# A change to a kernel

A Trainium2 kernel in Tile. Each change is traced through the code before it is run; then its result is given, and at the end why.

## The inputs

From the reference program:

~~~python
D_MODEL = 2048
BATCH = 1
SEQ = 512
DEPTH = 1
DEC_BATCH = 8
DEC_SEQ = 4
PAST_LEN = 512
PAGE_SIZE = 128
POOL_WIDTH = D_MODEL // 2
POOL_WINDOWS = (2, 4, 8, 16)
POOL_GROUP = POOL_WIDTH // len(POOL_WINDOWS)
POOL_HIST = max(POOL_WINDOWS) - 1
N_HEADS = 16
HEAD_DIM = 64
N_KV_HEADS = 4
GROUP = N_HEADS // N_KV_HEADS
N_KV_SLOTS = 6
N_PAGED_SLOTS = 4
CMP_BLOCK = 32
SEL_BLOCK = 64
N_SELECT = 16
WINDOW = 512
FORCE_BONUS = 1.0e4
Q_BLOCK = 64
ATTN_SCALE = HEAD_DIM ** -0.5
N_BUCKETS = 32
MAX_DISTANCE = 128
D_FF = 5632
CONV_WIDTH = 3
N_BRANCHES = 2
EPS = 1e-6
Q_WIDTH = N_HEADS * HEAD_DIM
KV_WIDTH = N_KV_SLOTS * N_KV_HEADS * HEAD_DIM
SPLIT_SIZES = (POOL_WIDTH, Q_WIDTH, KV_WIDTH, 3 * N_HEADS, N_BRANCHES * D_MODEL)
IN_WIDTH = sum(SPLIT_SIZES)
kernel_name = 'hybrid_pool_nsa_convffn_decode_step'
~~~

The reference program's inputs, by name, type and shape:

~~~text
x_prompt: float32 [1, 512, 2048]
x_sample: float32 [8, 4, 2048]
cache_kv: float32 [1, 40, 128, 4, 4, 64]
page_table: int32 [8, 4]
state_kv_win: float32 [1, 8, 512, 2, 4, 64]
state_pool: float32 [1, 8, 15, 1024]
state_conv: float32 [1, 8, 2, 5632]
g_pre_mix: float32 [1, 2048]
w_in: float32 [1, 2048, 7728]
pe_cmp_k: float32 [1, 32, 64]
w1_cmp_k: float32 [1, 32, 64, 64]
w2_cmp_k: float32 [1, 64, 64]
pe_cmp_v: float32 [1, 32, 64]
w1_cmp_v: float32 [1, 32, 64, 64]
w2_cmp_v: float32 [1, 64, 64]
rel_bias: float32 [32, 16]
w_pool_grp: float32 [1, 4, 256, 256]
pool_scale: float32 [1, 1024]
w_pool_proj: float32 [1, 1024, 2048]
w_nsa_proj: float32 [1, 1024, 2048]
w_out: float32 [1, 2048, 2048]
g_post_mix: float32 [1, 2048]
g_pre_ffn: float32 [1, 2048]
w_up: float32 [1, 2048, 11264]
conv_w: float32 [1, 3, 5632]
conv_b: float32 [1, 5632]
w_down: float32 [1, 5632, 2048]
g_post_ffn: float32 [1, 2048]
~~~

## The kernel

This version passes the check below. Parts that the changes do not touch are left out, as marked.

~~~python
import math
from contextlib import ExitStack
import numpy as np
import concourse.bacc as bacc
import concourse.bass as bass
import concourse.tile as tile
from concourse import bass_utils, mybir
from concourse.bass import ds
from concourse._compat import with_exitstack
F32 = mybir.dt.float32
F32R = mybir.dt.float32r
I32 = mybir.dt.int32
AF = mybir.ActivationFunctionType
OP = mybir.AluOpType
AX = mybir.AxisListType
PSUM = bass.MemoryType.PSUM
DRAM = bass.MemoryType.DRAM
P = 128
D = 2048
KT = D // P
SEQ = 512
NB = 8
NS = 4
TOK = SEQ + NB * NS
H2 = TOK // 2
NH = 16
PAST = 512
PAGE = 128
NPG = PAST // PAGE
DFF = 5632
FT = DFF // P
EPS = 1e-6
NEG = -1.0e30
LSTRIP = 384
WINDOWS = (2, 4, 8, 16)
CHUNKS = [(0, 4), (4, 12), (12, 20), (20, 28), (28, 36), (36, 40), (40, 44)]
KH = KT // 2
M_KV, M_Q, M_NG, M_GA, M_GB, M_POOL = 0, 12, 20, 21, 37, 53
GATES = [(M_GA + i // 2) if i % 2 == 0 else (M_GB + i // 2) for i in range(32)]
BOTH = (0, 1)
NSPLIT = 8
WX0, WX1 = 6, 30
def kinner(mat, m, kts=None, halves=BOTH):
    kts = list(range(KT) if kts is None else kts)
    return [(tuple((mat, k, m) for k in kts[i:i + 8]), halves) for i in range(0, len(kts), 8)]
def kouter(mat, ms):
    return [(tuple((mat, k + i, m) for i in range(2) for m in ms), BOTH) for k in range(0, KT, 2)]
def grp(gs):
    return [(tuple(("grp%d" % g, k, m) for g in gs for m in range(2) for k in range(2)), BOTH)]
def plan():
# ... lines 51 to 69 left out
    for h in BOTH:
        for m in range(KT - NSPLIT, KT):
            u += kinner("out", m, halves=(h,))
    for j in range(0, FT, 2):
        u += [(quad(i, q), (0,)) for q in (0, 1) for i in (j, j + 1)]
    for j in range(FT):
        u += [(quad(j, q), (0,)) for q in ("s2", "s1", "s3", 3, "s4")]
    for a, b in CHUNKS:
# ... lines 78 to 80 left out
        else:
            for hs in (BOTH,) if b < FT else ((0,), (1,)):
                for m in range(0, KT, 2):
                    u += [(tuple(("dn", k, m + i) for i in range(2) for k in range(a, b)), hs)]
    return u
def quad(j, q):
    if isinstance(q, str):
        return tuple((q, k, j) for k in range(KH))
    return tuple(("up", q % 2 * KH + k, (FT if q < 2 else 0) + j) for k in range(KH))
def computed(b):
    return b[0][0][0] == "s"
def stored(units):
    return [b for b, _ in units if not computed(b)] + [quad(j, 2) for j in range(FT)]
def offsets(units):
    at, n = {}, 0
    for b in stored(units):
        if b not in at:
            at[b] = n
            n += len(b) * P * P
    return at, n
def bucket(dist):
    n = np.maximum(dist, 0)
    nf = np.maximum(n, 1).astype(np.float32)
    large = 16 + (np.log(nf / np.float32(16)) / np.float32(math.log(8.0)) * np.float32(16)).astype(np.int32)
    large = np.minimum(large, 31)
    return np.where(n < 16, n, large)
def onehot(dist):
    flat = dist.reshape(-1)
    o = np.zeros((33, flat.size), np.float32)
    b = bucket(flat)
    ok = flat >= 0
    idx = np.arange(flat.size)
    o[b[ok], idx[ok]] += 1.0
    o[31, idx[ok]] -= 1.0
    o[32, idx[~ok]] = 1.0
    return o
# ... lines 117 to 137 left out
MISC = (("c_id", P), ("c_bd", P), ("c_hm", 48), ("c_wm", 4), ("c_val", 1), ("c_cnt", 64), ("peX", 32),
        ("psc", 8))
class Weights:
    RAW, PARTS = 3, 3
    def __init__(self, nc, pool, dram, units):
        self.nc, self.pool, self.dram, self.units = nc, pool, dram, units
        self.i = self.nd = self.ns = 0
        self.raw, self.done = {}, {}
        self.ahead, self.depth = 1, 1
        self.off, _ = offsets(units)
        self.kept, self.again = {}, {}
        self.given, self.hooks = set(), {}
        self.whole = False
    def width(self, i):
        return len(self.units[i][0]) * P
    def load(self, n):
        while self.nd < min(n, len(self.units)):
            if self.nd in self.again or self.nd in self.given:
                self.nd += 1
                continue
            i = self.nd
            t = self.pool.tile([P, 1024], F32, name=f"wr{i}", tag="wraw", bufs=self.RAW)
            self.fetch(t, self.units[i][0])
            self.raw[i] = t
            self.nd += 1
    def fetch(self, t, blocks):
        w, o = len(blocks) * P, self.off[blocks]
        self.nc.sync.dma_start(t[:, :w], self.dram[o:o + P * w].rearrange("(p c) -> p c", c=w))
    def split(self, i, part):
        if i in self.again:
# ... lines 168 to 175 left out
        elif part == 0:
            self.load(i + 1)
            self.done[i] = (self.pool.tile([P, 1024], F32R, name=f"wh{i}", tag="whi", bufs=self.PARTS),
                            self.pool.tile([P, 1024], F32R, name=f"wl{i}", tag="wlo", bufs=self.PARTS))
        hi, lo = self.done[i]
        w = self.width(i)
        c = slice(0, w // 2) if part < 2 else slice(w // 2, w)
        raw = self.raw[i]
        if self.whole:
            c = slice(0, w)
        if self.whole and part in (1, 2):
            return
        if part % 2 == 0:
            self.nc.scalar.copy(hi[:, c], raw[:, c])
        else:
            self.nc.vector.tensor_tensor(lo[:, c], raw[:, c], hi.bitcast(F32)[:, c], OP.subtract)
        if part == 3:
            del self.raw[i]
            self.ns = i + 1
    def finish(self, i):
        while self.ns <= i:
            for part in range(4):
                self.split(self.ns, part)
    def get(self):
        i = self.i
        self.i += 1
        self.finish(i)
        for f in self.hooks.pop(i, ()):
            f()
        self.load(i + 1 + self.depth)
        return self.units[i] + self.done.pop(i)
    def progress(self, n, total):
        j = self.i - 1 + self.ahead
        if j >= len(self.units) or (j < self.ns):
            return
        at = [max(1, total // 8), 3 * total // 8, total // 2, 3 * total // 4]
        if n in at:
            part = at.index(n)
            if part == 0:
                self.finish(j - 1)
            self.split(j, part)
            if part == 3:
                self.load(self.i + 1 + self.depth)
@with_exitstack
def layer(ctx: ExitStack, tc: tile.TileContext, a: dict):
# ... lines 221 to 223 left out
    V, S, G, T = nc.vector, nc.scalar, nc.gpsimd, nc.tensor
    def pool(name, side=None, space=None, bufs=1):
        kw = dict(name=name, bufs=bufs)
        if side:
            kw["side"] = side
        if space:
            kw["space"] = space
        es = ExitStack()
        p = es.enter_context(tc.tile_pool(**kw))
        return p, es
# ... lines 234 to 237 left out
    psp, ps_es = pool("ps", space=PSUM)
    ws = Weights(nc, wp, a["wst"], plan())
    gains = cp.tile([P, 4, KT], F32, name="gains")
    r1 = cp.tile([P, TOK], F32, name="r1")
    ones = cp.tile([P, P], F32, name="ones")
    eps = cp.tile([P, 1], F32, name="eps")
    G.memset(ones, 1.0 / D)
    G.memset(eps, EPS)
    sg_d = dr.tile([32, P, TOK], F32, name="sg_d")
    strip_d = dr.tile([NH, P * LSTRIP], F32, name="strip_d")
    h1_d = dr.tile([P, KT, TOK], F32, name="h1_d")
    stash_d = dr.tile([FT, P, TOK], F32, name="stash_d")
    act_d = dr.tile([FT, P, TOK], F32, name="act_d")
    HS = (slice(0, H2), slice(H2, TOK))
    def split_of(hi, lo):
        return lambda mat, k, h: (hi[:, k, HS[h]], lo[:, k, HS[h]])
    bg = {"gen": None, "credit": 0.0, "rate": 0.0}
    deferred = []
    def tick(x=1.0):
        for d in deferred:
            d[0] -= x
        while deferred and deferred[0][0] <= 0:
            deferred.pop(0)[1]()
        if bg["gen"] is None:
            return
        bg["credit"] += bg["rate"] * x
        while bg["credit"] >= 1.0 and bg["gen"] is not None:
            bg["credit"] -= 1.0
            if next(bg["gen"], "end") == "end":
                bg["gen"] = None
    def drain():
        while bg["gen"] is not None:
            if next(bg["gen"], "end") == "end":
                bg["gen"] = None
        while deferred:
            deferred.pop(0)[1]()
    def later(n, fn):
        deferred.append([n, fn])
    def unit(psof, X, first, last, done=None, byk=False, skip=False):
        blocks, halves, hi, lo = ws.get()
        if byk:
            order = [(n, h) for n in range(len(blocks)) for h in halves]
        else:
            order, n = [], 0
            while n < len(blocks):
                e = n
                while e < len(blocks) and blocks[e][::2] == blocks[n][::2]:
                    e += 1
                order += [(j, h) for h in halves for j in range(n, e)]
                n = e
        for i, (n, h) in enumerate(order):
            mat, k, m = blocks[n]
            xh, xl = X(mat, k, h)
            ps = psof(mat, m)[h]
            wh, wl = hi[:, n * P:(n + 1) * P], lo[:, n * P:(n + 1) * P]
            T.matmul(ps, wh, xh, start=first(k), stop=False, skip_group_check=skip)
            T.matmul(ps, wh, xl, start=False, stop=False, skip_group_check=skip)
            T.matmul(ps, wl, xh, start=False, stop=last(k), skip_group_check=skip)
            ws.progress(i + 1, len(order))
            if done and last(k):
                done(m, h)
            tick(0.5)
    def pair(name, k):
        tag, n = (("g", 2), ("tr", 2), ("qk", 3))[k % 3]
        return [psp.tile([P, 512], F32, name=f"{name}_{h}", tag=tag, bufs=n)[:, :H2] for h in range(2)]
    def bank(name, k, h):
        t = psp.tile([P, 512], F32, name=name, tag=("g", "g", "tr", "tr")[k % 4], bufs=2)[:, :H2]
        return [t, None] if h == 0 else [None, t]
    def full(mat, m, ps, X, done=None):
        for _ in range(2):
            unit(lambda *_: ps, X, lambda k: k == 0, lambda k: k == KT - 1, done)
    def norm_factor(accums, out, name, refine=None):
        n = out.shape[-1]
        p = psp.tile([P, 512], F32, name=name, tag="o", bufs=1)[:, :n]
        for i, x in enumerate(accums):
            T.matmul(p, ones, x, start=(i == 0), stop=(i == len(accums) - 1))
        S.activation(out, p, AF.Sqrt, bias=eps)
# ... lines 315 to 323 left out
    uh = up.tile([P, KT, TOK], F32R, name="uh")
    ul = up.tile([P, KT, TOK], F32R, name="ul")
    U = split_of(uh, ul)
    qzp, qz_es = pool("qz", "right")
    qz = qzp.tile([P, 8, TOK], F32, name="qz")
    kzp, kz_es = pool("kz", "right")
    kz = kzp.tile([P, 4, TOK], F32, name="kz")
    VN = kzp.tile([P, 2, 4, 256], F32, name="VN")
    kcblk = kzp.tile([P, 2, 32], F32, name="kcblk")
    vcrep = kzp.tile([P, 2, P], F32, name="vcrep")
    gT = kzp.tile([P, 4, 48], F32, name="gT")
    cst = kzp.tile([P, NH, 28], F32, name="cst")
    s2p, s2_es = pool("s2", "right")
    knew = s2p.tile([P, 2, 64], F32, name="knew")
    vnew = s2p.tile([64, 256], F32, name="vnew")
    kcS = s2p.tile([P, 2, P], F32, name="kcS")
    vcS = s2p.tile([P, 256], F32, name="vcS")
    gTs = s2p.tile([32, 48], F32, name="gTs")
    ngz = s2p.tile([P, TOK], F32, name="ngz")
    strip_s = s2p.tile([P, 132], F32, name="strip_s")
    t1p, t1_es = pool("t1", "right")
    cz = t1p.tile([P, 4, TOK], F32, name="cz")
    vz = t1p.tile([P, 4, TOK], F32, name="vz")
# ... lines 347 to 349 left out
    acc = xp.tile([P, TOK], F32, name="acc")
    tmpn = xp.tile([P, H2], F32, name="tmpn")
    tmps = xp.tile([P, H2], F32, name="tmps")
    xt = {}
    def load_x(k):
        xt[k] = xp.tile([P, TOK], F32, name=f"x{k}", tag="x", bufs=6)
        nc.sync.dma_start(xt[k], a["xT"][:, k, :])
    def split_x(k):
        g = gains[:, 0, k:k + 1]
        S.activation(uh[:, k, :], xt[k], AF.Copy, bias=0.0, scale=g)
        V.scalar_tensor_tensor(ul[:, k, :], xt[k], g, uh.bitcast(F32)[:, k, :], OP.mult, OP.subtract)
    def square_x(k):
        if k == 0:
            S.activation(acc, xt[k], AF.Square)
        else:
            sq = xp.tile([P, TOK], F32, name=f"sq{k}", tag="sq", bufs=3)
            S.activation(sq, xt[k], AF.Square)
            G.tensor_tensor(acc, acc, sq, OP.add)
    const_tiles = {}
    def load_consts():
        misc = cp.tile([P, sum(w for _, w in MISC)], F32, name="misc")
        S.dma_start(misc, a["misc"])
        c0 = 0
        for n, w in MISC:
            const_tiles[n] = misc[:, c0:c0 + w]
            c0 += w
        for n, shp, dt_ in (("c_sel", [32, 4 * P], F32), ("ptab", [1, NB * NPG], I32)):
            const_tiles[n] = cp.tile(shp, dt_, name=n)
            S.dma_start(const_tiles[n], a[n])
    psA = {k: pair(f"st{k}", k) for k in range(3)}
    warm = psp.tile([P, 512], F32, name="warm", tag="o", bufs=1)
# ... lines 381 to 411 left out
    def dest_kv(m):
        slot, pr = m // 2, m % 2
        if slot < 2:
            return cz[:, slot * 2 + pr, :]
        if slot in (2, 4):
            return kz[:, (slot - 2) + pr, :]
        return vz[:, (slot - 3) + pr, :]
    def out_kv(m):
        if m < 8:
            nc.sync.dma_start(a["kvT"][m], dest_kv(m))
        else:
            nc.sync.dma_start(a["winT"][m - 8], dest_kv(m)[:, :SEQ])
    def evac_in(m, ps, h):
        sl = HS[h]
        if m < M_Q:
            V.tensor_tensor(dest_kv(m)[:, sl], ps[h], r1[:, sl], OP.mult)
            if h == 1:
                later(5, lambda: out_kv(m))
                ready["kv"] = m + 1
        elif m < M_NG:
            V.scalar_tensor_tensor(qz[:, m - M_Q, sl], ps[h], 0.125, r1[:, sl], OP.mult, OP.mult)
        else:
            V.tensor_tensor(ngz[:48, sl], ps[h][:48], r1[:48, sl], OP.mult)
            ready["ng"] = h == 1
    ready = {"kv": 0, "ng": False}
    def first_evac():
        for m in range(3):
            for h in range(2):
                evac_in(m, psA[m], h)
    xp_es.close()
    def wait(n):
        for _ in range(n):
            yield
    def bias_stage():
        bp, bes = pool("bias", "right")
        tb = bp.tile([33, NH], F32, name="tb")
        S.dma_start(tb[0:32, :], a["relb"])
        V.memset(tb[32:33, :], NEG)
        oh = cp.tile([P, TOK], F32, name="oh", tag="gz", bufs=2)[:33, :LSTRIP]
        S.dma_start(oh, a["c_oh"])
        def load_ohc(j):
            t = bp.tile([33, 4 * P], F32, name=f"ohc{j}", tag="ohc", bufs=1)
            S.dma_start(t, a["c_ohc"][:, j * P:(j + 4) * P])
            return t
        ohc = load_ohc(0)
        yield from wait(16)
        p = psp.tile([P, 512], F32, name="psb", tag="tr", bufs=2)
        T.matmul(p[:NH, :LSTRIP], tb, oh, start=True, stop=True)
        sb = cp.tile([P, TOK], F32, name="sb", tag="gz", bufs=2)[:NH, :LSTRIP]
# ... lines 461 to 467 left out
        pc = psp.tile([P, 512], F32, name="pscb", tag="tr", bufs=2)
# ... lines 469 to 481 left out
    def page(eng, i):
        return eng.value_load(const_tiles["ptab"][0:1, i:i + 1], min_val=0, max_val=a["cache"].shape[0] - 1)
    def compress_stage():
        wpool, wes = pool("cw", "right")
        w1s = [wpool.tile([P, 16, 64], F32, name=f"w1_{kv}") for kv in range(2)]
        w2s = [wpool.tile([P, P], F32, name=f"w2_{kv}") for kv in range(2)]
        rep = wpool.tile([P, 2, P], F32, name="rep")
# ... lines 489 to 496 left out
        def gather(kv, pr):
            X = wpool.tile([P, (NB + 1) * NPG + 1, 2, 64], F32, name=f"X{kv}{pr}", tag="X", bufs=1)
            c0 = (kv * 2 + pr) * P
            for b in range(NB):
                for g in range(NPG):
                    pg = page(G, b * NPG + g)
                    G.dma_start(X[:, b * NPG + g].rearrange("p r c -> p (r c)"),
                                a["cache"][ds(pg, 1)].rearrange("o p c -> p (o c)")[:, c0:c0 + P])
            return X
        X = gather(0, 0)
        yield from bias_stage()
        yield from wait(WX0)
        for kv in range(2):
            w1, w2 = w1s[kv], w2s[kv]
            peX = const_tiles["peX"]
            for pr in range(2):
                hid = wpool.tile([P, 144], F32, name=f"hid{kv}{pr}", tag="hid", bufs=2)
# ... lines 514 to 525 left out
                ps = psp.tile([P, 512], F32, name=f"cps{kv}{pr}", tag="o", bufs=1)
                XV = X.rearrange("p s r (n l) -> p s r n l", l=16)
# ... lines 528 to 535 left out
                if nx < 4:
                    X = gather(nx // 2, nx % 2)
                peb = wpool.tile([P, 1], F32, name=f"peb{kv}{pr}", tag="peb", bufs=2)
# ... lines 539 to 541 left out
                p2 = psp.tile([P, 512], F32, name=f"cp2{kv}{pr}", tag="tr", bufs=2)
# ... lines 543 to 548 left out
                else:
# ... lines 550 to 556 left out
                    p3 = psp.tile([P, 512], F32, name=f"cp3{pr}", tag="tr", bufs=2)
# ... lines 558 to 561 left out
    def natural_stage():
# ... lines 563 to 565 left out
        vt = np_.tile([P, 2, 64], F32, name="vt")
# ... lines 567 to 570 left out
        for s in range(2):
            for pr in range(2):
                p = psp.tile([P, 512], F32, name=f"vn{s}{pr}", tag="tr", bufs=2)
# ... lines 574 to 577 left out
        for pr in range(2):
            p = psp.tile([P, 512], F32, name=f"vw{pr}", tag="tr", bufs=2)
# ... lines 580 to 583 left out
    def gate_stage():
# ... lines 585 to 591 left out
        p = psp.tile([P, 512], F32, name="gtp", tag="tr", bufs=2)
# ... lines 593 to 596 left out
        p = psp.tile([P, 512], F32, name="gtp2", tag="tr", bufs=2)
# ... lines 598 to 601 left out
    def sample_stage():
        sp, ses = pool("smp", "right")
        def load_k(gi):
            ks = sp.tile([P, 2, 2, 512], F32, name=f"ks{gi}", tag="ks", bufs=1)
            kw = sp.tile([P, 2, 2, 512], F32, name=f"kw{gi}", tag="kw", bufs=1)
            nc.sync.dma_start(kw, a["kwT"][2 * gi:2 * gi + 2].rearrange("b p r k -> p b r k"))
            for b2 in range(2):
                for g in range(NPG):
                    pg = page(G, (gi * 2 + b2) * NPG + g)
                    src = a["cache"][ds(pg, 1)].rearrange("o p c -> p (o c)")
                    G.dma_start(ks[:, b2, :, g * PAGE:(g + 1) * PAGE], src[:, 512:768].rearrange("p (r k) -> p r k", r=2))
            return ks, kw
        def load_v(gi):
            vs = sp.tile([P, 2, 4, 256], F32, name=f"vs{gi}", tag="vs", bufs=1)
            vw = sp.tile([P, 2, 4, 256], F32, name=f"vw{gi}", tag="vw", bufs=1)
            nc.sync.dma_start(vw, a["vw"][2 * gi:2 * gi + 2].rearrange("b p t c -> p b t c"))
            for b2 in range(2):
                for g in range(NPG):
                    pg = page(G, (2 * gi + b2) * NPG + g)
                    src = a["cache"][ds(pg, 1)].rearrange("o p c -> p (o c)")
                    G.dma_start(vs[:, b2, g, :], src[:, 768:1024])
            return vs, vw
        def keep_k(gi, kw):
            for b2 in range(2):
                nc.sync.dma_start(a["okT"][2 * gi + b2][:, :, 0:508], kw[:, b2, :, 4:512])
        def keep_v(gi, vw):
            for b2 in range(2):
                b = 2 * gi + b2
                nc.sync.dma_start(a["ov"][b, 124:508].rearrange("(t p) c -> p t c", p=P), vw[:, b2, 1:4, :])
                nc.sync.dma_start(a["ov"][b, 0:124], vw[4:128, b2, 0, :])
        qS = sp.tile([P, NB, 2, 32], F32, name="qS")
        gS = sp.tile([P, 4, 3], F32, name="gS")
        bias = sp.tile([P, 4, 192], F32, name="biasS")
# ... lines 635 to 659 left out
        for gi in range(4):
            p = psp.tile([P, 512], F32, name=f"gs{gi}", tag="tr", bufs=2)
            T.matmul(p[:, :48], const_tiles["c_sel"][:, gi * P:(gi + 1) * P], gTs, start=True, stop=True)
            tmp = sp.tile([P, 48], F32, name=f"gst{gi}", tag="gst", bufs=2)
# ... lines 664 to 672 left out
        for gi in range(4):
            (ks, kw), (vs, vw) = nk, nv
            pA = [psp.tile([P, 512], F32, name=f"sA{gi}{i}", tag="qk", bufs=3) for i in range(2)]
            pC = psp.tile([P, 512], F32, name=f"sC{gi}", tag="o", bufs=1)
# ... lines 677 to 697 left out
            m = sp.tile([P, 16], F32, name=f"m{gi}", tag="m", bufs=2)
# ... lines 699 to 706 left out
            pt = sp.tile([P, 1216], F32, name=f"p{gi}", tag="p", bufs=1)
# ... lines 708 to 723 left out
            pT = sp.tile([P, 10, P], F32, name=f"pT{gi}", tag="pT", bufs=1)
            segs = [(0, 128), (128, 128), (256, 128), (384, 128), (576, 128), (704, 128), (832, 128), (960, 128), (1088, 128), (512, 64)]
            for s0 in (0, 4, 8):
                p = psp.tile([P, 512], F32, name=f"sT{gi}{s0}", tag="tr", bufs=2)
# ... lines 728 to 738 left out
            po = psp.tile([P, 512], F32, name=f"so{gi}", tag="o", bufs=1)
# ... lines 740 to 759 left out
            om = sp.tile([P, P], F32, name=f"om{gi}", tag="om", bufs=1)
# ... lines 761 to 763 left out
            p = psp.tile([P, 512], F32, name=f"oT{gi}", tag="tr", bufs=2)
# ... lines 765 to 773 left out
    def prompt_stage():
        pp, pes = pool("prm", "right")
        vstrip = strip_d[:, 127:127 + P * 383].rearrange("h (p c) -> h p c", c=383)
        for pr in range(2):
            hh, ll = {}, {}
            for br in range(2):
                h_ = hh[br] = pp.tile([P, 2, 512], F32R, name=f"hh{pr}{br}", tag=f"hh{br}", bufs=1)
                l_ = ll[br] = pp.tile([P, 2, 512], F32R, name=f"ll{pr}{br}", tag=f"ll{br}", bufs=1)
# ... lines 782 to 790 left out
            def prep(g):
                t = pr * 4 + g
                s_ = pp.tile([P, 2, 512], F32R, name=f"qs{t}", tag="qs", bufs=2)
# ... lines 794 to 801 left out
                b_ = pp.tile([P, 2, 256], F32, name=f"bs{t}", tag="bs", bufs=2)
                nc.sync.dma_start(b_, vstrip[2 * t:2 * t + 2, :, 0:256].rearrange("h p c -> p h c"))
                strips[g] = b_
            pc = psp.tile([P, 512], F32, name=f"pc{pr}", tag="tr", bufs=2)
# ... lines 806 to 810 left out
            sc = pp.tile([P, 4, 8, 16], F32, name=f"sc{pr}", tag="sc", bufs=1)
            sm = pp.tile([P, 3, 4, 8], F32, name=f"sm{pr}", tag="sm", bufs=1)
# ... lines 813 to 833 left out
            pct = psp.tile([P, 512], F32, name=f"pct{pr}", tag="tr", bufs=2)
            for qt in range(4):
                T.transpose(pct[:, qt * P:(qt + 1) * P], sc[:, qt].rearrange("p h n -> p (h n)"), ident)
            PcT = pp.tile([P, 512], F32, name=f"PcT{pr}", tag="PcT", bufs=1)
            S.copy(PcT, pct)
            yield
            def qk(i):
# ... lines 841 to 843 left out
                m = pp.tile([P, 6], F32, name=f"mm{pr}{i}", tag="mm", bufs=4)
                ps = []
                for par in range(2):
                    p = psp.tile([P, 512], F32, name=f"qk{pr}{i}{par}", tag="qk", bufs=3)
# ... lines 848 to 854 left out
            def soft(i):
                n = (units[i][2] + 1) * P
                ps, _, m = st[i]
                pt = pp.tile([P, 2, 512], F32, name=f"pt{pr}{i}", tag="pt", bufs=3)
                for par in range(2):
                    S.activation(pt[:, par, :n], ps[par][:, :n], AF.Exp, bias=m[:, par:par + 1], accum_out=m[:, 2 + par:3 + par])
                st[i][0] = pt
            def scale(i):
                g, br, qt = units[i]
                n = (qt + 1) * P
                pt, _, m = st[i]
                V.reciprocal(m[:, 2:4], m[:, 2:4])
                t = pr * 4 + g
                V.tensor_tensor(m[:, 4:6], m[:, 2:4], gT[:, qt, (br + 1) * 16 + 2 * t:(br + 1) * 16 + 2 * t + 2], OP.mult)
                for par in range(2):
                    V.tensor_scalar(pt[:, par, :n], pt[:, par, :n], m[:, 4 + par:5 + par], None, OP.mult)
            def tr(i, par):
                g, br, qt = units[i]
                n = (qt + 1) * P
                p = psp.tile([P, 512], F32, name=f"tr{pr}{i}{par}", tag="tr", bufs=2)
                for kt in range(qt + 1):
                    T.transpose(p[:, kt * P:(kt + 1) * P], st[i][0][:, par, kt * P:(kt + 1) * P], ident)
                o = pp.tile([P, 512], F32, name=f"pT{pr}{i}{par}", tag=f"pT{par}", bufs=2)
                if par == 0:
                    S.copy(o[:, :n], p[:, :n])
                else:
                    V.tensor_copy(o[:, :n], p[:, :n])
                st[i][1].append(o)
            def pv(i):
                g, br, qt = units[i]
                t = pr * 4 + g
                if br == 0 and qt == 0:
                    oacc[g] = psp.tile([P, 512], F32, name=f"oa{t}", tag="o", bufs=1)
# ... lines 888 to 922 left out
    def background():
        yield from compress_stage()
        yield from natural_stage()
        t1_es.close()
        yield from sample_stage()
        s2_es.close()
        yield from prompt_stage()
# ... lines 930 to 932 left out
    for m in range(3, 21):
        ps = pair(f"in{m}", 0) if m > 3 else [psp.tile([P, 512], F32, name=f"in3_{h}", tag=t, bufs=n)[:, :H2]
# ... lines 935 to 937 left out
    def gate_tile(i, ps, h):
        if h == 0:
            gz[i] = cp.tile([P, TOK], F32, name=f"gz{i}", tag="gz", bufs=2)
        z = gz[i]
        V.tensor_tensor(z[:, HS[h]], ps[h], r1[:, HS[h]], OP.mult)
        def rest():
            S.activation(z[:, HS[h]], z[:, HS[h]], AF.Tanh, scale=0.5)
            if h == 1:
                nc.sync.dma_start(sg_d[i], gz.pop(i))
        later(1.5, rest)
    bg["rate"] = 1.0
# ... lines 949 to 954 left out
    Ah = ap_.tile([P, 8, TOK], F32R, name="Ah")
    Al = ap_.tile([P, 8, TOK], F32R, name="Al")
    mp, mp_es = pool("mix", "right")
    pooled = {}
    XE = 15 + SEQ + NB * 19
    px = {}
    def mix(m, ps, h):
        if h == 0:
            x = px[m] = mp.tile([P, XE], F32, name=f"px{m}", tag="px", bufs=2)
            G.memset(x[:, 0:15], 0.0)
            V.tensor_tensor(x[:, 15:15 + H2], ps[0], r1[:, :H2], OP.mult)
            return
        g = m // 2
# ... lines 968 to 970 left out
        S.dma_start(xs[:, :, 0:15], a["sp"][:, m])
        V.tensor_tensor(x[:, 15 + H2:15 + SEQ], ps[1][:, :SEQ - H2], r1[:, H2:SEQ], OP.mult)
        V.tensor_tensor(xs[:, :, 15:19], ps[1][:, SEQ - H2:H2].rearrange("p (b k) -> p b k", k=4),
                        r1[:, SEQ:].rearrange("p (b k) -> p b k", k=4), OP.mult)
        nc.sync.dma_start(a["poolo"][m, :, 0:15], x[:, SEQ:SEQ + 15])
        nc.sync.dma_start(a["poolo"][m, :, 15:].rearrange("p (b k) -> p b k", k=15), xs[:, :, 4:19])
        cur = x
        sh = 1
        while sh < w:
            n = mp.tile([P, XE], F32, name=f"s{m}_{sh}", tag="s", bufs=2)
# ... lines 981 to 984 left out
        if m % 2 == 0:
            pooled[g] = (mp.tile([P, 2, TOK], F32R, name=f"plh{g}", tag="plh", bufs=3),
                         mp.tile([P, 2, TOK], F32R, name=f"pll{g}", tag="pll", bufs=3))
        later(13, lambda: mix_end(m, x, xs, cur))
    def mix_end(m, x, xs, cur):
        g = m // 2
        w = WINDOWS[g]
        o = mp.tile([P, TOK], F32, name=f"pl{m}", tag="pl", bufs=2)
# ... lines 993 to 996 left out
        V.scalar_tensor_tensor(o[:, SEQ:].rearrange("p (b k) -> p b k", k=4), cs[:, :, 15:19], 1.0 / w, xs[:, :, 15:19],
                               OP.mult, OP.subtract)
        ph, pl_ = pooled[g]
        S.copy(ph[:, m % 2, :], o)
        V.tensor_tensor(pl_[:, m % 2, :], o, ph.bitcast(F32)[:, m % 2, :], OP.subtract)
    def grp_unit(gs):
        pss, cur = {}, [None]
        def psof(mat, m):
            if (mat, m) not in pss:
                pss[mat, m] = pair(f"{mat}_{m}", len(pss) + 2)
            cur[0] = mat
            return pss[mat, m]
        def X(mat, k, h):
            ph, pl_ = pooled[int(mat[3:])]
            return ph[:, k, HS[h]], pl_[:, k, HS[h]]
        def done(m, h):
            o = int(cur[0][3:]) * 2 + m
            ps = pss[cur[0], m]
            sc_ = const_tiles["psc"][:, o:o + 1]
            S.activation(Ah[:, o, HS[h]], ps[h], AF.Copy, bias=0.0, scale=sc_)
            V.scalar_tensor_tensor(Al[:, o, HS[h]], ps[h], sc_, Ah.bitcast(F32)[:, o, HS[h]], OP.mult, OP.subtract)
# ... lines 1018 to 1031 left out
    mh = mgp.tile([P, KT, TOK], F32R, name="mh")
    ml = mgp.tile([P, KT, TOK], F32R, name="ml")
    op_, op_es = pool("osplit", "left")
    oh_ = op_.tile([P, 8, TOK], F32R, name="oh_")
    ol_ = op_.tile([P, 8, TOK], F32R, name="ol_")
    gp_, gp_es = pool("gload", "right")
    def split_o(t):
        S.copy(oh_[:, t, :], qz[:, t, :])
        V.tensor_tensor(ol_[:, t, :], qz[:, t, :], oh_.bitcast(F32)[:, t, :], OP.subtract)
    for t in range(8):
        later(1 + t * 1.9, lambda t=t: split_o(t))
    def load_gate(m):
        ga = cp.tile([P, TOK], F32, name=f"ga{m}", tag="gz", bufs=2)
        gb = gp_.tile([P, TOK], F32, name=f"gb{m}", tag="gb", bufs=2)
        S.dma_start(ga, sg_d[2 * m])
        S.dma_start(gb, sg_d[2 * m + 1])
        return ga, gb
    AX_, OX = split_of(Ah, Al), split_of(oh_, ol_)
    def merge(m, ga, gb):
        V.tensor_tensor(ga, ga, gb, OP.add)
        S.activation(mh[:, m, :], ga, AF.Copy, bias=0.0, scale=0.5)
        V.scalar_tensor_tensor(ml[:, m, :], ga, 0.5, mh.bitcast(F32)[:, m, :], OP.mult, OP.subtract)
# ... lines 1054 to 1074 left out
    vh0, vl0 = [v0p.tile([P, KT, H2], F32R, name=n) for n in ("vh0", "vl0")]
    mop, mo_es = pool("mo", "right")
    mo = mop.tile([P, KT, TOK], F32, name="mo")
    hp_, hp_es = pool("h1", "right")
    acc2 = hp_.tile([P, TOK], F32, name="acc2")
    acc3 = hp_.tile([P, TOK], F32, name="acc3")
    r2 = r1
    rm = hp_.tile([P, TOK], F32, name="rm")
    MX = split_of(mh, ml)
    def add_square(accum, src, first, pl_, name, tag="sq", bufs=2):
        if first:
            S.activation(accum, src, AF.Square)
        else:
            sq = pl_.tile([P, src.shape[-1]], F32, name=name, tag=tag, bufs=bufs)
            S.activation(sq, src, AF.Square)
            G.tensor_tensor(accum, accum, sq, OP.add)
    def h1_chain(h):
        sl = HS[h]
        xr, sq = {}, {}
        def load(k):
            xr[k] = hp_.tile([P, H2], F32, name=f"xr{h}_{k}", tag="xr", bufs=4)
            nc.sync.dma_start(xr[k], a["xT"][:, k, sl])
        for k in range(3):
            load(k)
# ... lines 1099 to 1101 left out
        for k in range(KT + 2):
# ... lines 1103 to 1108 left out
            if 1 <= k <= KT:
                j = k - 1
                t = mo[:, j, sl]
                sq[j] = acc3[:, sl] if j == 0 else hp_.tile([P, H2], F32, name=f"sqh{h}_{j}", tag="sqh", bufs=3)
                S.activation(sq[j], t, AF.Square)
                nc.sync.dma_start(h1_d[:, j, sl], t)
            if k > 2:
                G.tensor_tensor(acc3[:, sl], acc3[:, sl], sq.pop(k - 2), OP.add)
# ... lines 1117 to 1120 left out
        for k in range(KT + 1):
# ... lines 1122 to 1124 left out
            if h == 0:
                if k < KT:
                    S.copy(vh0[:, k, :], t)
                if k:
                    V.tensor_tensor(vl0[:, k - 1, :], mo[:, k - 1, sl], vh0.bitcast(F32)[:, k - 1, :], OP.subtract)
            yield
    forms = {}
    def form_stage():
# ... lines 1133 to 1135 left out
        for n in ("b22", "t1", "t2", "t3", "t4"):
            forms[n] = [tp.tile([P, KH, H2], F32R, name=n + p) for p in "hl"]
        def lo(n, i, t):
            V.tensor_tensor(forms[n][1][:, i, :], t, forms[n][0].bitcast(F32)[:, i, :], OP.subtract)
        for i in range(KH):
            b11, b12, b21, b22 = [mo[:, k, HS[h]] for k in (i, KH + i) for h in BOTH]
            hi = lambda n, t: S.copy(forms[n][0][:, i, :], t)
            V.tensor_tensor(b11, b12, b11, OP.subtract)
            hi("b22", b22)
# ... lines 1145 to 1156 left out
            yield
            hi("t4", b21)
            lo("t2", i, b22)
            yield
            lo("t4", i, b21)
            yield
        mo_es.close()
        ffn["fw"], ffn["fw_es"] = pool("quarters", "left")
    def mo_evac(m, ps, h):
        V.tensor_copy(mo[:, m, HS[h]], ps[h])
        add_square(acc2[:, HS[h]], mo[:, m, HS[h]], m == 0, hp_, f"sqm{m}_{h}")
    for m in range(KT - NSPLIT):
        ps = pair(f"wo{m}", m % 3)
        full("out", m, ps, MX, lambda m, h: mo_evac(m, ps, h))
    ws.whole = True
    for h in range(2):
        for m in range(KT - NSPLIT, KT):
# ... lines 1174 to 1178 left out
    mg_es.close()
    raws, ffn = {}, {}
    first_sum = ws.i + 2 * FT
    fs, fs_es = pool("fstart", "left")
    cw = fs.tile([P, FT, 4], F32, name="cw")
    S.dma_start(cw, a["cw"])
    ch = fs.tile([P, FT, NB, 2], F32, name="ch")
    S.dma_start(ch, a["sc"])
    co = fs.tile([P, FT, 18], F32, name="co")
    edge = fs.tile([P, FT, 2], F32, name="edge")
    def quarter(j, q, bufs=1):
        t = raws[j, q] = ffn["fw"].tile([P, 1024], F32, name=f"wq{q}_{j}", tag=f"q{q}", bufs=bufs)
        ws.fetch(t, quad(j, q))
    def weight_sum(j, n, x, y, op):
        t = raws[j, n] = ffn["fw"].tile([P, 1024], F32, name=f"w{n}_{j}", tag="sum", bufs=3)
        V.tensor_tensor(t, raws[j, x], raws[j, y], op)
    def hook(i, f):
        ws.hooks.setdefault(i, []).append(f)
    def give(j, b):
        def fetch():
            quarter(j, 2)
            quarter(j, 0)
        def fetch_last():
            quarter(j, 3, 2)
            ws.raw[b + 3] = raws[j, 3]
        def s1():
            weight_sum(j, "s1", 2, 3, OP.add)
            ws.raw[b + 1] = raws[j, "s1"]
        def s2():
            weight_sum(j, "s2", "s1", 0, OP.subtract)
            ws.raw[b] = raws[j, "s2"]
            quarter(j, 1)
        def s3():
            weight_sum(j, "s3", 0, 2, OP.subtract)
            ws.raw[b + 2] = raws[j, "s3"]
        def s4():
            weight_sum(j, "s4", 1, "s2", OP.subtract)
            ws.raw[b + 4] = raws[j, "s4"]
        for x, f in ((-6, fetch_last), (-5, fetch), (-3, s1), (-2, s2), (-1, s3), (1, s4)):
            hook(b + x, f)
        ws.given.update(range(b, b + 5))
    for j in range(FT):
        give(j, first_sum + 5 * j)
    bg["gen"], bg["rate"], bg["credit"] = form_stage(), 0.4, 1.0
    VX = lambda mat, k, h: (vh0[:, k, :], vl0[:, k, :])
    def first_conv(j, ps, st):
        c = st[:, HS[1]]
        S.activation(c, ps, AF.Identity, bias=cw[:, j, 3:4], scale=cw[:, j, 2:3])
        S.copy(edge[:, j, :], ps[:, H2 - 2:])
        def rest():
            V.scalar_tensor_tensor(c[:, 1:], ps[:, :H2 - 1], cw[:, j, 1:2], c[:, 1:], OP.mult, OP.add)
            V.scalar_tensor_tensor(c[:, 2:], ps[:, :H2 - 2], cw[:, j, 0:1], c[:, 2:], OP.mult, OP.add)
            S.activation(c, c, AF.Gelu_apprx_tanh)
        later(1, rest)
        later(3, lambda: nc.sync.dma_start(stash_d[j], st))
    for j in range(0, FT, 2):
        pa = [psp.tile([P, 512], F32, name=f"p1_{i}", tag=t, bufs=2)[:, :H2] for i, t in ((j, "g"), (j + 1, "tr"))]
        st = {}
        for q in range(2):
            for i in range(2):
                unit(lambda *_: [pa[i]], VX, lambda k: k == 0, lambda k: k % KH == KH - 1, skip=True)
                if q == 0:
                    st[i] = cp.tile([P, TOK], F32, name=f"st{j + i}", tag="gz", bufs=2)
                    S.copy(st[i][:, HS[0]], pa[i])
                else:
                    first_conv(j + i, pa[i], st[i])
    drain()
    v0_es.close()
    GE = 2 + SEQ - H2 + NB * 6
    gw, gw_es = pool("gate", "right")
    ge, stash = {}, {}
    def prefetch(j):
        stash[j] = cp.tile([P, TOK], F32, name=f"sl{j}", tag="gz", bufs=2)
        nc.sync.dma_start(stash[j], stash_d[j])
        g = ge[j] = gw.tile([P, GE], F32, name=f"ge{j}", tag="ge", bufs=2)
        S.copy(g[:, 0:2], edge[:, j, :])
        S.copy(g[:, 2 + SEQ - H2:].rearrange("p (b k) -> p b k", k=6)[:, :, 0:2], ch[:, j])
    def conv(j, val):
        g = ge.pop(j)
        o = SEQ - H2
        gs = g[:, 2 + o:].rearrange("p (b k) -> p b k", k=6)
        c = gw.tile([P, GE], F32, name=f"cv{j}", tag="cv", bufs=2)
        n = GE - 2
        def first():
            S.activation(c[:, :n], g[:, :n], AF.Identity, bias=cw[:, j, 3:4], scale=cw[:, j, 0:1])
            S.copy(co[:, j, 0:2], g[:, o:o + 2])
            S.copy(co[:, j, 2:].rearrange("p (b k) -> p b k", k=2), gs[:, :, 4:6])
        def rest():
            V.scalar_tensor_tensor(c[:, :n], g[:, 1:n + 1], cw[:, j, 1:2], c[:, :n], OP.mult, OP.add)
            V.scalar_tensor_tensor(c[:, :n], g[:, 2:n + 2], cw[:, j, 2:3], c[:, :n], OP.mult, OP.add)
            S.activation(c[:, :n], c[:, :n], AF.Gelu_apprx_tanh)
        def last():
            V.tensor_tensor(val[:, :o], val[:, :o], c[:, :o], OP.mult)
            V.tensor_tensor(val[:, o:].rearrange("p (b k) -> p b k", k=4),
                            val[:, o:].rearrange("p (b k) -> p b k", k=4),
                            c[:, 2 + o:].rearrange("p (b k) -> p b k", k=6)[:, :, 0:4], OP.mult)
            nc.sync.dma_start(act_d[j][:, HS[1]], val)
        later(0.4, first)
        later(1.6, rest)
        later(4.6, last)
    act = {}
    ap0, ap0_es = pool("act0", "right")
    def act_prep(j, pl_, tag, n):
        i = j % 2
        if i == 0:
            act[j] = [pl_.tile([P, 2, TOK], F32R, name=f"{t}{j}", tag=tag + t, bufs=n) for t in "hl"]
        else:
            act[j] = act[j - 1]
        raw = gw.tile([P, TOK], F32, name=f"ar{j}", tag="ar", bufs=2)
        nc.sync.dma_start(raw, act_d[j])
        yield
        yield
        hi, lo = act[j]
        S.copy(hi[:, i, :], raw)
        yield
        V.tensor_tensor(lo[:, i, :], raw, hi.bitcast(F32)[:, i, :], OP.subtract)
        yield
    def preps(c0, c1, pl_, tag, n):
        for j in range(c0, c1):
            yield from act_prep(j, pl_, tag, n)
    prefetch(0)
    for j in range(FT):
        pa, ph = [psp.tile([P, 512], F32, name=f"u{t}{j}", tag=t, bufs=2)[:, :H2] for t in ("g", "tr")]
        def product(ps, form, start):
            xh, xl = forms[form]
            unit(lambda *_: [ps], lambda mat, k, h: (xh[:, k % KH, :], xl[:, k % KH, :]),
                 lambda k: start and k % KH == 0, lambda k: k % KH == KH - 1, skip=True)
        st, g = stash.pop(j), ge[j]
        u = gw.tile([P, TOK], F32, name=f"us{j}", tag="us", bufs=2)
        u2, u3 = u[:, HS[0]], u[:, HS[1]]
        val = gw.tile([P, H2], F32, name=f"val{j}", tag="val", bufs=2)
        a1 = gw.tile([P, H2], F32, name=f"act{j}", tag="act", bufs=2)
        T.matmul(pa, ident, st[:, HS[0]], start=True, stop=False, skip_group_check=True)
        product(pa, "t2", False)
        S.copy(u2, pa)
        product(ph, "t1", True)
        product(pa, "t3", False)
        S.copy(u3, pa)
        V.tensor_tensor(val, u3, ph, OP.add)
        product(pa, "t4", False)
        V.tensor_tensor(a1, st[:, HS[1]], pa, OP.mult)
        nc.sync.dma_start(act_d[j][:, HS[0]], a1)
        if j + 1 < FT:
            prefetch(j + 1)
        product(ph, "b22", False)
        V.tensor_tensor(g[:, 2:2 + SEQ - H2], u2[:, :SEQ - H2], ph[:, :SEQ - H2], OP.add)
        V.tensor_tensor(g[:, 2 + SEQ - H2:].rearrange("p (b k) -> p b k", k=6)[:, :, 2:6],
                        u2[:, SEQ - H2:].rearrange("p (b k) -> p b k", k=4),
                        ph[:, SEQ - H2:].rearrange("p (b k) -> p b k", k=4), OP.add)
        conv(j, val)
        if j == FT - 4:
            bg["gen"], bg["rate"], bg["credit"] = preps(*CHUNKS[0], ap0, "a0", 2), 0.3, 1.0
    drain()
    nc.sync.dma_start(a["convo"], co)
    ws.whole = False
    ffn["fw_es"].close()
    forms["es"].close()
    fs_es.close()
    yp, y_es = pool("y", "left")
    y = yp.tile([P, KT, TOK], F32, name="y")
    adp, ad_es = pool("acts", "left")
    cnt = [0]
    def nextpair(name):
        cnt[0] += 1
        return pair(name, cnt[0] % 3)
    sqf, hr = {}, {}
    def residual(h, i):
        tl = adp.tile([P, 2, TOK], F32R, name=f"hr{h}_{i}", tag="a" + "hl"[h], bufs=8)
        v = tl.bitcast(F32).rearrange("p k c -> p (k c)").rearrange("p (k c) -> p k c", k=4)
        nc.sync.dma_start(v, h1_d[:, 4 * i:4 * i + 4, HS[h]])
        hr[h, i] = v
    def final(h):
# ... lines 1351 to 1356 left out
        for k in range(KT):
            t = y[:, k, sl]
            E = G if h == 1 and k % 3 == 2 else V
# ... lines 1360 to 1363 left out
            E = G if h == 0 and k % 3 == 2 else E
            E.tensor_tensor(t, t, hr[h, k // 4][:, k % 4, :], OP.add)
            if k % 2:
                nc.sync.dma_start(a["yT"][:, k - 1:k + 1, sl], y[:, k - 1:k + 1, sl])
            yield
    DX = lambda mat, k, h: (act[k][0][:, k % 2, HS[h]], act[k][1][:, k % 2, HS[h]])
    for ci, (c0, c1) in enumerate(CHUNKS):
        first, last = (lambda k: k == c0), (lambda k: k == c1 - 1)
        if ci + 1 < len(CHUNKS):
            bg["gen"], bg["rate"], bg["credit"] = preps(*CHUNKS[ci + 1], adp, "a", 8), 0.6 if ci == 0 else 0.3, 1.0
            def done(m, h):
                if ci == 0:
                    S.copy(y[:, m, HS[h]], pss[m][h])
                else:
                    V.tensor_tensor(y[:, m, HS[h]], y[:, m, HS[h]], pss[m][h], OP.add)
# ... lines 1379 to 1387 left out
        accf = cp.tile([P, TOK], F32, name="accf", tag="gz", bufs=2)
        rf = cp.tile([P, TOK], F32, name="rf", tag="gz", bufs=2)
        for n in range(2, 8):
            i = ws.i + n
            ws.kept[i] = tuple(kp.tile([P, 1024], F32R, name=f"k{t}{n}") for t in "hl")
            ws.again[i + 8] = i
        for h in range(2):
            for m0 in range(0, KT, 2):
                pss = {m: bank(f"dn{h}_{m}", m, h) for m in (m0, m0 + 1)}
                def done(m, h):
                    V.tensor_tensor(y[:, m, HS[h]], y[:, m, HS[h]], pss[m][h], OP.add)
                    yh = y[:, m, HS[h]]
                    if m == 0:
                        S.activation(accf[:, HS[h]], yh, AF.Square)
                    else:
                        q = sqf[h, m] = kp.tile([P, H2], F32, name=f"sqf{m}_{h}", tag="sqf", bufs=4)
                        S.activation(q, yh, AF.Square)
                        if m < KT - 2:
                            G.tensor_tensor(accf[:, HS[h]], accf[:, HS[h]], q, OP.add)
                    if h == 1 and m < KT - 3:
                        S.activation(yh, yh, AF.Copy, bias=0.0, scale=gains[:, 3, m:m + 1])
# ... lines 1409 to 1424 left out
def host_inputs(i):
# ... lines 1426 to 1442 left out
    for b, at in off.items():
# ... lines 1444 to 1466 left out
    o["sp"] = np.ascontiguousarray(f["state_pool"][0].reshape(NB, 15, 8, P).transpose(3, 2, 0, 1))
    o["sc"] = np.ascontiguousarray(f["state_conv"][0].reshape(NB, 2, FT, P).transpose(3, 2, 0, 1))
    o["misc"] = np.ascontiguousarray(np.concatenate([o.pop(n) for n, _ in MISC], 1))
    cwb = np.concatenate([f["conv_w"][0], f["conv_b"]], 0)
    o["cw"] = np.ascontiguousarray(cwb.reshape(4, FT, P).transpose(2, 1, 0))
    return o
OUTS = {"yT": (P, KT, TOK), "kvT": (8, P, TOK), "winT": (4, P, SEQ), "okT": (NB, P, 2, 512), "ov": (NB, 512, 256),
        "poolo": (8, P, 135), "convo": (P, FT, 18)}
def build(ins, run=None):
    nc = bacc.Bacc("TRN2", target_bir_lowering=False, num_devices=1)
    aps = {n: nc.dram_tensor(n, v.shape, mybir.dt.from_np(v.dtype), kind="ExternalInput").ap() for n, v in ins.items()}
    for n, s in OUTS.items():
        aps[n] = nc.dram_tensor(n, s, F32, kind="ExternalOutput").ap()
    with tile.TileContext(nc) as tc:
        layer(tc, aps)
    return nc
# ... lines 1483 to 1500 left out
def kernel(**inputs):
    ins = host_inputs(inputs)
    nc = build(ins)
    res = bass_utils.run_bass_kernel_spmd(nc, [ins], core_ids=[0])
    r = res.results[0]
    return finish({n: np.asarray(r[n]).reshape(s) for n, s in OUTS.items()})
~~~

## The check

Each version is built for the chip and then run in the instruction-level simulator with its race detector on. The run must end, and the outputs must be finite and agree with the reference within bounds. A version can fail by a data race, a semaphore race, a deadlock, NaN or inf, wrong values, a read of memory that it has not written, or a refusal by the build. The simulator fills memory that was never written with NaN and refuses most reads of bytes that still belong to an earlier tile. Tile gives a tile its slot at its first write; tiles of one tag take their slots in the order in which the code first writes them, while other ready work may be reordered; a deadlock over slots is found when the kernel is built.

## Change 1, to the kernel above

~~~diff
--- before.py
+++ after.py
@@ -73,7 +73,7 @@
     for j in range(0, FT, 2):
         u += [(quad(i, q), (0,)) for q in (0, 1) for i in (j, j + 1)]
     for j in range(FT):
-        u += [(quad(j, q), (0,)) for q in ("s2", "s1", "s3", 3, "s4")]
+        u += [(quad(j, q), (0,)) for q in ("s2", "s1", "s3", "s4", 3)]
     for a, b in CHUNKS:
         if b - a == 8:
             for m in range(KT):
@@ -1200,21 +1200,21 @@
             quarter(j, 0)
         def fetch_last():
             quarter(j, 3, 2)
-            ws.raw[b + 3] = raws[j, 3]
+            ws.raw[b + 4] = raws[j, 3]
         def s1():
+            quarter(j, 1)
             weight_sum(j, "s1", 2, 3, OP.add)
             ws.raw[b + 1] = raws[j, "s1"]
         def s2():
             weight_sum(j, "s2", "s1", 0, OP.subtract)
             ws.raw[b] = raws[j, "s2"]
-            quarter(j, 1)
         def s3():
             weight_sum(j, "s3", 0, 2, OP.subtract)
             ws.raw[b + 2] = raws[j, "s3"]
         def s4():
             weight_sum(j, "s4", 1, "s2", OP.subtract)
-            ws.raw[b + 4] = raws[j, "s4"]
-        for x, f in ((-6, fetch_last), (-5, fetch), (-3, s1), (-2, s2), (-1, s3), (1, s4)):
+            ws.raw[b + 3] = raws[j, "s4"]
+        for x, f in ((-6, fetch_last), (-5, fetch), (-3, s1), (-2, s2), (-1, s3), (0, s4)):
             hook(b + x, f)
         ws.given.update(range(b, b + 5))
     for j in range(FT):
@@ -1250,7 +1250,7 @@
     def prefetch(j):
         stash[j] = cp.tile([P, TOK], F32, name=f"sl{j}", tag="gz", bufs=2)
         nc.sync.dma_start(stash[j], stash_d[j])
-        g = ge[j] = gw.tile([P, GE], F32, name=f"ge{j}", tag="ge", bufs=2)
+        g = ge[j] = gw.tile([P, GE], F32, name=f"ge{j}", tag="ge", bufs=3)
         S.copy(g[:, 0:2], edge[:, j, :])
         S.copy(g[:, 2 + SEQ - H2:].rearrange("p (b k) -> p b k", k=6)[:, :, 0:2], ch[:, j])
     def conv(j, val):
@@ -1304,28 +1304,27 @@
             unit(lambda *_: [ps], lambda mat, k, h: (xh[:, k % KH, :], xl[:, k % KH, :]),
                  lambda k: start and k % KH == 0, lambda k: k % KH == KH - 1, skip=True)
         st, g = stash.pop(j), ge[j]
-        u = gw.tile([P, TOK], F32, name=f"us{j}", tag="us", bufs=2)
-        u2, u3 = u[:, HS[0]], u[:, HS[1]]
+        u2 = gw.tile([P, H2], F32, name=f"us{j}", tag="us", bufs=2)
         val = gw.tile([P, H2], F32, name=f"val{j}", tag="val", bufs=2)
         a1 = gw.tile([P, H2], F32, name=f"act{j}", tag="act", bufs=2)
+        if j + 1 < FT:
+            prefetch(j + 1)
         T.matmul(pa, ident, st[:, HS[0]], start=True, stop=False, skip_group_check=True)
         product(pa, "t2", False)
         S.copy(u2, pa)
         product(ph, "t1", True)
+        S.copy(val, ph)
         product(pa, "t3", False)
-        S.copy(u3, pa)
-        V.tensor_tensor(val, u3, ph, OP.add)
-        product(pa, "t4", False)
-        V.tensor_tensor(a1, st[:, HS[1]], pa, OP.mult)
-        nc.sync.dma_start(act_d[j][:, HS[0]], a1)
-        if j + 1 < FT:
-            prefetch(j + 1)
+        V.tensor_tensor(val, val, pa, OP.add)
         product(ph, "b22", False)
         V.tensor_tensor(g[:, 2:2 + SEQ - H2], u2[:, :SEQ - H2], ph[:, :SEQ - H2], OP.add)
         V.tensor_tensor(g[:, 2 + SEQ - H2:].rearrange("p (b k) -> p b k", k=6)[:, :, 2:6],
                         u2[:, SEQ - H2:].rearrange("p (b k) -> p b k", k=4),
                         ph[:, SEQ - H2:].rearrange("p (b k) -> p b k", k=4), OP.add)
         conv(j, val)
+        product(pa, "t4", False)
+        V.tensor_tensor(a1, st[:, HS[1]], pa, OP.mult)
+        nc.sync.dma_start(act_d[j][:, HS[0]], a1)
         if j == FT - 4:
             bg["gen"], bg["rate"], bg["credit"] = preps(*CHUNKS[0], ap0, "a0", 2), 0.3, 1.0
     drain()
~~~

### Trace

1. Hunks in order.
 - `plan`: the five units per `j` go from `s2, s1, s3, 3, s4` to `s2, s1, s3, s4, 3`.
 - `give`: `ws.raw[b+3]` and `ws.raw[b+4]` swap owners. `quarter(j, 1)` moves from the hook at b-2 to b-3 (tag `q1`, 1 slot). `s4` moves from b+1 to b (tag `sum`, 3 slots).
 - `prefetch`: tag `ge` goes from 2 to 3 slots.
 - Main loop: `us` shrinks from [P, TOK] to [P, H2], `prefetch(j + 1)` moves to the top (tags `gz`, `ge`), `u3` goes, `S.copy(val, ph)` is added, and `t4` with `a1` follows `b22` and `conv`.

2. Do units and products still match? `unit` takes the next unit through `ws.get()`, so call order decides. Old pairs were t2/s2, t1/s1, t3/s3, t4/quarter 3, b22/s4. New calls run t2, t1, t3, b22, t4 against s2, s1, s3, s4, 3. Each form keeps its weight. `raw[b+3] = raws[j, "s4"]` and `raw[b+4] = raws[j, 3]` agree with that plan. `quad(j,3)` has k = 8..15, and `k % KH` gives 0..7 for operand and stop. `offsets` drops computed units, so the relative order of stored blocks is unchanged.

3. Is each raw entry set before its split? With `ahead` = 2 (set in lines left out), unit i is split during unit i-2, after the hooks of i-2. raw[b] is set at b-2 and split in b-2; raw[b+1] at b-3, split in b-1; raw[b+2] at b-1, split in b; raw[b+3] at b, split in b+1; raw[b+4] at b-6, split in b+2. All are set in time. Part of `split` is left out, but the dictionary lookup is printed. For j = 0, b = `first_sum`, preceded by 88 first-phase units, so the earliest hook b-6 belongs to that phase, and `quarter(0,1)` comes after it.

4. Quarter slots.
 - `q1`: `quarter(j,1)` at b-3 needs `s4(j-1)`, whose hook is at b-5; earlier in code.
 - `q0`: `quarter(j+1,0)` at hook b follows its readers s2 (b-2) and s3 (b-1).
 - `q2`: its readers are s1 and s3, both before hook b.
 - `q3`, 2 slots: `quarter(j+2,3)` at b+4 needs the split of unit b+4, which `finish(i)` completes before the hooks of that same `get`.
 At hook b-1 the list order is s3(j), then fetch_last(j+1); at b it is s4(j), then fetch(j+1). The s4 operands quarter 1 (written from b-3) and s2 (from b-2) exist. These close.

5. Tag `sum`, 3 slots, four tiles per j. At hook b the slots hold s1 (unit b+1, already split in b-1), s2 (read by s4 itself) and s3 (unit b+2, not yet split). Previously s4 came at b+1, after s1 had been split. Now s4 can take only the slot of s1, whose last readers, the hi copy and lo subtract of unit b+1, stand earlier in code, in unit b-1. Is this a cycle? Those readers need raw s1 and the `whi`/`wlo` slots. Each of those tags has 3 slots, so unit b+1 takes the place of unit b-2, whose matmuls do not need s4(j). The lo subtract is on VectorE, as is s4, and comes first in code, so strict code order on that engine is no hang. The stated slot rule binds only first writes within a tag. The split of b+1 first-writes `whi`/`wlo`, not `sum`, is ready without s4, and stands before it in code. s1 is then released and s4 runs, in time for the split of b+3.

6. Does a further tile tighten that into a loop? s1(j+1) at b+2 takes the slot of s2, free after unit b's split and s4. s2(j+1) at b+3 takes the slot of s3, whose unit b+2 was split in b. s3(j+1) at b+4 takes the slot of s4, unit b+3, split in b+1. s4(j+1) at b+5 takes the slot of s1(j+1), unit b+6, split in b+4: the same order each trip. For the last j = 43 nothing follows. Quarter 1's successor, s1(j+1) and the split of b+3 hang on s4, and none feeds the split of b+1. s4's wait for the slot of s1 points only to earlier code and forms no cycle.

7. The PSUM arithmetic. `pa` opens with the identity matmul at start=True, adds t2, and u2 copies it. `ph` opens with t1 and `S.copy(val, ph)` takes it. `pa` adds t3 and val becomes t1 + pa, the former u3 + ph. Then `ph` adds b22, the g lines use u2 + ph as before, and `pa` adds t4 for a1. Is an old sum overwritten? No product but t1 has `start` True, so `first_mm` clears only `ph`'s bank there; `pa` and `ph` are separate tiles in separate banks. By the Trainium skill's PSUM page a synchronised mid-group read is allowed, and engines sharing a bank must not overlap; Tile's dependencies order val's copy before b22's write and val's add before t4's write.

8. Operand legality. `S.copy(val, ph)` reads 272 fp32 from PSUM into SBUF. `V.tensor_tensor(val, val, pa, OP.add)` has one PSUM tensor input, within the limit the Trainium skill's PSUM page sets. It is in place at equal addresses and fp32. u2 is [P, 272]; `u2[:, :240]` and the 32 columns after it, as 8x4, match the slices of `ph`. No use of `u3` remains in the printed lines.

9. `gz` with 2 slots: prefetch(j+1) at the top of j takes the slot of sl{j-1}, whose last reader is a1 of j-1, already traced. sl{j} stays live to its own a1. At j = 0 the slots hold sl0 and sl1; at j = 43 there is no prefetch. `accf` and `rf` come later still.

10. `ge` and deferred work. Each product has 8 blocks, 3 matmuls each and 0.5 tick per block: 4 ticks. conv(j) precedes t4, so `first` at 0.4 and `rest` at 1.6 run inside t4, and `last` at 4.6 runs early in t2 of j+1; `drain()` covers j = 43. `first` and `rest` finish with g before the next prefetch, and three slots exceed need. `last` uses val and c, each with 2 slots; val{j+1} has the other slot. `act_d` halves go to disjoint columns, and preps begin at j = 40 for rows 0..3, written long before.

11. Space: `us` falls by 272·4·2 = 2176 bytes and `ge` gains 290·4 = 1160 per partition, a net decrease in the `gate` pool.

12. Weighing. Order, arithmetic, slots and operands close. The riskiest new access is the write of s4 at hook b; the line that closes it is the lo subtract in `split` for unit b+1, which needs nothing from s4 and stands first in code. Left is a risk of a slot deadlock there. The forecast is a pass.

Verdict before the run: it passes the check (chance of passing: 73 in 100).

### Result

The version passed the check. It also gave the right result on a Trainium2 chip.

## Why change 1 passed

A near version deadlocked:

~~~text
DeadlockException: Deadlock detected!
Tile ge2_20870 (needed by I-20871, InstTensorCopy from kernel.py::1254) is waiting for a slot of tag 'ge' of pool 'gate' (bufs=2); all of that tag's slots are held by ge0_20685, ge1_20695.
If the tiles on a line above must be live at the same time, raise bufs= for their tag or give some of them another tag.
  line 1502, in kernel: nc = build(ins)
  line 1479, in build: with tile.TileContext(nc) as tc:
~~~

From that version to this one:

~~~diff
--- before.py
+++ after.py
@@ -1251,5 +1251,5 @@
         stash[j] = cp.tile([P, TOK], F32, name=f"sl{j}", tag="gz", bufs=2)
         nc.sync.dma_start(stash[j], stash_d[j])
-        g = ge[j] = gw.tile([P, GE], F32, name=f"ge{j}", tag="ge", bufs=2)
+        g = ge[j] = gw.tile([P, GE], F32, name=f"ge{j}", tag="ge", bufs=3)
         S.copy(g[:, 0:2], edge[:, j, :])
         S.copy(g[:, 2 + SEQ - H2:].rearrange("p (b k) -> p b k", k=6)[:, :, 0:2], ch[:, j])
@@ -1322,8 +1322,8 @@
                         u2[:, SEQ - H2:].rearrange("p (b k) -> p b k", k=4),
                         ph[:, SEQ - H2:].rearrange("p (b k) -> p b k", k=4), OP.add)
+        conv(j, val)
         product(pa, "t4", False)
         V.tensor_tensor(a1, st[:, HS[1]], pa, OP.mult)
         nc.sync.dma_start(act_d[j][:, HS[0]], a1)
-        conv(j, val)
         if j == FT - 4:
             bg["gen"], bg["rate"], bg["credit"] = preps(*CHUNKS[0], ap0, "a0", 2), 0.3, 1.0
~~~

The weak place is tag `ge`. `prefetch(j + 1)` now stands at the top of the loop, so `ge2` is first written in trip 1 before that trip's products. It needs a slot while `ge1` is live.

In the near version, `bufs=2` holds and `conv(j, val)` comes after `t4`. `conv` only queues `first` and `rest`, and each product gives 4 ticks, so the reads of `ge0` are traced inside `t2` of trip 1. These reads come after the `S.copy` that first writes `ge2`. The message fits this: `ge2` waits, and `ge0` and `ge1` hold both slots. The deciding rule comes from the message and the code: a slot returns only after its tile's last access, and here no reordering brought those reads forward. Why the scheduler did not do so is not printed.

In the passing version `conv(j, val)` precedes `product(pa, "t4", False)`. `first` (0.4) is traced after one block and `rest` (1.6) after four, both before the next `prefetch`. `bufs=3` adds a slot besides. By the printed order either edit alone would likely suffice; neither was run alone. The older kernel was protected by calling `prefetch(j + 1)` after `t4`, when `rest` of the previous trip had been traced.

The trace in hindsight. The forecast was right. Step 10 decided it: it placed `first` and `rest` inside `t4`, before the next prefetch, and noted that three slots exceed the need. Step 12 named the `s4` write as the riskiest, while the near run broke at `ge`. The pass settles the question in steps 5 and 6 for this build: the `s4` write at hook b did not deadlock. Those steps rested on where the splits stand in code and on `split`, which is partly left out; in the near run no reordering rescued a first write traced ahead of the reads whose slot it needed.

To carry over. When a prefetch moves earlier in a loop, list the deferred readers of the tile whose slot it takes, and check by tick count that they are traced before the new first write or that the tag has a further slot.
